# A change to a kernel

A Trainium2 kernel in raw Bass. Each change is traced through the code before it is run; then its result is given, and at the end why.

## The inputs

From the reference program:

~~~python
D_MODEL = 1024
BATCH = 1
SEQ = 256
DEPTH = 2
HEAD_DIM = 64
N_HEADS_DIFF = 4
N_HEADS_FOX = 4
N_HEADS_SB = 4
N_HEADS_DSA = 4
N_IDX_HEADS = 8
IDX_DIM = 64
TOPK_MAX = 256
ROPE_THETA = 500000.0
ROPE_DIM = HEAD_DIM // 4
Q_BLOCK = 128
D_FF = 2816
N_BRANCH = 4
NORM_EPS = 1e-6
SUBLN_EPS = 1e-5
W_DIFF = N_HEADS_DIFF * 2 * HEAD_DIM
W_FOX = N_HEADS_FOX * HEAD_DIM
W_SB = N_HEADS_SB * HEAD_DIM
W_DSA = N_HEADS_DSA * HEAD_DIM
IN_SPLITS = (
    W_DIFF, W_DIFF, W_DIFF,
    W_FOX, W_FOX, W_FOX, N_HEADS_FOX,
    W_SB, W_SB, W_SB,
    W_DSA, W_DSA, W_DSA, N_IDX_HEADS * IDX_DIM, IDX_DIM, N_IDX_HEADS,
)
IN_WIDTH = sum(IN_SPLITS)
DEPTH_2 = 1
CTX_LEN = 256
GRID_W = 64
H_A = 4
DK_A = 128
DV_A = 128
C_A = H_A * DV_A
SHORT_CONV = 5
CHUNK = 64
H_B = 8
N_B = 64
C_B = H_B * N_B
LORA_W = 64
LORA_A = 64
LORA_G = 128
A_COLS = 4 * C_A + 4 * H_A
B_COLS = 3 * C_B + 2 * LORA_W + 2 * LORA_A + LORA_G
IN_COLS = A_COLS + B_COLS + 2 * D_MODEL
N_GROUPS = 4
TOP_K = 2
def setup_inputs(seed=0):
    out = dict(first_inputs(seed))
    for name, value in second_inputs(seed + 1).items():
        if name != "x":
            out[name + "_2"] = value
    return out
def setup_inputs(seed=0):
    import zlib
    import numpy as np
    out = dict(_drawn_inputs(seed))
    spreads = {}
    factors = {'ffn1_norm': 3.379,
     'mix_norm': 2.924,
     'lam_q2': 7.79,
     'lam_k2': 3.192,
     'diff_gain': 5.582,
     'b_gate': 8.0,
     'ffn2_norm': 4.225,
     'ada_b_2': 5.162,
     'norm_mix_g_2': 3.646,
     'gdn_a_log_2': 3.123,
     'gdn_onorm_g_2': 7.61,
     'rwkv_w2_2': 6.528,
     'rwkv_a0_2': 8.0,
     'rwkv_k_k_2': 35.024,
     'rwkv_k_a_2': 4.048,
     'rwkv_lnx_g_2': 64.0,
     'rwkv_lnx_b_2': 64.0,
     'router_grp_b_2': 200.0,
     'router_exp_b_2': 56.832,
     'c_ctx_2': 4.399,
     'norm_ffn_g_2': 8.0,
     'router_grp_2': 4.484,
     'router_exp_2': 4.494,
     'moe_w_gate_2': 4.345,
     'moe_w_up_2': 4.003,
     'moe_w_down_2': 4.021}
    for name, (base, spread) in spreads.items():
        noise = np.random.default_rng([zlib.crc32(name.encode()), seed]).standard_normal(out[name].shape)
        drawn = base * np.exp(spread * noise) if base else spread * noise
        out[name] = __import__('jax').numpy.asarray(drawn.astype(out[name].dtype))
    for name, factor in factors.items():
        out[name] = (out[name] * factor).astype(out[name].dtype)
    return out
~~~

## The kernel

This version passes the check below. Parts that the changes do not touch are left out, as marked.

~~~python
import math
from contextlib import ExitStack
import numpy as np
import concourse.bass as bass
from concourse import mybir
F32 = mybir.dt.float32
F32R = mybir.dt.float32r
I32 = mybir.dt.int32
ALU = mybir.AluOpType
ACT = mybir.ActivationFunctionType
AXX = mybir.AxisListType.X
T = 256
DM = 1024
KD = 8
# ... lines 15 to 26 left out
C_I64, C_P64, C_Q64, C_L64 = 2690, 2754, 3010, 3138
C_SEL = 3906
NC = 3908
def constants():
    j = np.arange(128)[:, None]
    t = np.arange(128)[None, :]
    one = np.ones((128, 128))
# ... lines 34 to 42 left out
    same = j // 64 == t // 64
    put(C_RW, -DECAY * same * ((j < t) - 0.5), -DECAY * same * ((j <= t) - 0.5),
        -DECAY * same * ((j > t) - 0.5), -DECAY * same * ((j >= t) - 0.5))
    j64, t64 = j % 64, t[:, 0:64]
    put(C_I64, j64 == t64)
    put(C_P64, j64 < t64, j64 <= t64, j64 > t64, j64 >= t64)
    put(C_Q64, j64 >= t64, j64 <= t64)
    for k in range(6):
        b = 1 << k
        m = (j64 // (2 * b) == t64 // (2 * b)) & (j64 % (2 * b) < b) & (t64 % (2 * b) >= b)
        put(C_L64 + 64 * k, m)
        put(C_L64 + 64 * (6 + k), (t64 // (2 * b) == j64 // (2 * b)) & (t64 % (2 * b) < b) & (j64 % (2 * b) >= b))
    put(C_IND, (j // 64) == np.arange(2)[None, :])
    put(C_NUM, t + 0 * j)
# ... lines 57 to 69 stand in the diff
    gdn_rows="kb k_dec", inv_0="inv_own", rw_v="bt kt pr bon e1l both yb_v").items() for name in names.split()}
class Counts:
    def __init__(self, nc, stack, known):
        self.nc, self.stack, self.known = nc, stack, known
        self.sems, self.n, self.value = {}, {}, {}
    def sem(self, name):
        name = SHARED.get(name, name)
        if name not in self.sems:
            self.sems[name] = self.stack.enter_context(self.nc.semaphore("s_" + name))
        return self.sems[name]
    def did(self, name, *key, by=1):
        count = SHARED.get(name, name)
        self.n[count] = self.n.get(count, 0) + by
        self.value[(name, *key)] = self.n[count]
        return self.sem(name), by
    def at(self, name, *key):
        return self.sem(name), self.known[(name, *key)] if self.known else 1
# ... lines 87 to 90 left out
        self.engine, self.seen = engine, {}
    def wait_ge(self, sem, value):
        if self.seen.get(id(sem), 0) < value:
            self.engine.wait_ge(sem, value)
            self.seen[id(sem)] = value
NL = 2
NSLOT = 3
SEG = dict(aq=0, ak=512, av=1024, bq=1536, bk=1792, bv=2048, bf=2304, cq=2308, ck=2564, cv=2820,
# ... lines 99 to 102 left out
K_SEGS = [("aq", 512, 0), ("ak", 512, 512), ("bq", 256, 1024), ("bk", 256, 1280), ("bf", 4, 1536),
          ("cq", 256, 1540), ("ck", 256, 1796), ("dq", 256, 2052), ("dk", 256, 2308),
# ... lines 105 to 109 left out
TILES = dict(aq=0, ak=4, bq=8, bk=10, cq=12, ck=14, dq=16, dk=18, diq=20, dik=24)
# ... lines 111 to 115 left out
A_Z, A_AB, B_0, G_0 = 1536, 2048, 2064, 3984
# ... lines 117 to 171 left out
def program(nc, A, out, known):
    stack = ExitStack()
    with stack:
        counts = Counts(nc, stack, known)
        did, at, upto = counts.did, counts.at, counts.upto
        PE, DV, AC, PO, SP = (Queue(x) for x in (nc.tensor, nc.vector, nc.scalar, nc.gpsimd, nc.sync))
        V, S, P, M = nc.vector, nc.scalar, nc.gpsimd, nc.tensor
# ... lines 179 to 185 left out
        SM = sb("SM", O_SM, [1300])
# ... lines 187 to 193 left out
        def bank(product, *readers, among=every_bank):
            n = bank_at.get(among, 0)
            b = among[n % len(among)]
            bank_at[among] = n + 1
            for mark in bank_free[b]:
                PE.wait_ge(*at(*mark))
            bank_free[b] = readers
            bank_of[product] = b
            return PS[b]
        def ps_of(*product):
            return PS[bank_of[product]]
# ... lines 205 to 212 left out
        def cst(col, n=128):
            return CST[:, col:col + n]
        ident, ones = cst(C_ID), cst(C_ONE)
# ... lines 216 to 219 left out
        def mm(o, lhsT, rhs, start, stop):
            return M.matmul(o, lhsT, rhs, start=start, stop=stop, skip_group_check=True)
# ... lines 222 to 233 left out
        def job(key, fill, free):
            job_no[key] = len(jobs)
            jobs.append((fill, free))
# ... lines 237 to 242 left out
        def fill_k(w, k0, nk, c0, nc_):
            def f(slot):
                v = slot[:, 0:nk * nc_].rearrange("p (k n) -> p k n", k=nk)
                return [(v, rows(w)[:, k0:k0 + nk, c0:c0 + nc_])]
            return f
# ... lines 248 to 266 left out
        def jobs_ffn(f, wgu, wd):
            for j in range(11):
                job(("gu", f, j), fill_gu(wgu, 256 * j), ("low", f"f{f}", 2 * j + (1 if f else 2)))
                i = ada_at(f, 2 * j)
                if i is not None:
                    job(("ada", i), fill_k(A["ada_w_2"][0], 0, KD, 512 * i, 512), ("ada", i))
            for g in range(2):
                for i, (k0, nk) in enumerate(((0, 8), (8, 8), (16, 6))):
                    job(("down", f, 3 * g + i), fill_k(wd, k0, nk, 512 * g, 512),
                        ("low", f"f{f}", 22 + 2 * (3 * g + i) + (1 if f else 2)))
        for l in range(NL):
            jobs_ffn(2 * l, A["ffn1_w_gu"][l], A["ffn1_w_down"][l])
            for i, (a, b) in enumerate(GROUPS):
                job(("in", l, i), fill_k(A["w_in"][l], 0, KD, a, b - a), ("low", f"p{l}", 2 * i + 1))
            for i in range(8):
                job(("gate", l, i), fill_k(A["w_gate"][l], 0, KD, 512 * i, 512), ("gate", l, 4 * i + 3))
            job(("br_bc", l), fill_two(l), ("branch", l, 1, 7))
            job(("br_d", l), fill_k(A["w_br_d"][l], 0, 2, 0, DM), ("branch", l, 3, 7))
            job(("br_a", l), fill_k(A["w_br_a"][l], 0, 4, 0, DM), ("low", f"b{l}", 1))
            for g in range(2):
                job(("out", l, g), fill_k(A["w_out"][l], 0, KD, 512 * g, 512), ("low", f"b{l}", 3 + 2 * g))
            jobs_ffn(2 * l + 1, A["ffn2_w_gu"][l], A["ffn2_w_down"][l])
        w2in = A["w_in_2"][0]
# ... lines 290 to 296 stand in the diff
                ("shift", min(4 * i + 3, 14)))
        job(("o", 0), fill_k(A["w_o_a_2"][0], 0, 4, 0, DM), ("merge", 0, 7))
        for i in range(2):
            for u in range(2):
                job(("mgate", i, u), fill_k(w2in, 0, KD, G_0 + 1024 * i + 512 * u, 512), ("mgate", i, 4 * u + 3))
        job(("o", 1), fill_k(A["w_o_b_2"][0], 0, 4, 0, DM), ("merge", 1, 7))
        for u in range(2):
            job(("out2", u), fill_k(A["w_out_2"][0], 0, KD, 512 * u, 512), ("out2", 4 * u + 3))
        pairs = [(("e", 0), ("e", 1))]
        pairs += [(("e", e), ("e", e + 1), ("d", e - 2)) for e in range(2, 32, 2)] + [(("d", 30),)]
        PAIRS = [x for step in pairs for x in step]
        first_expert = len(jobs)
        def slot_of(*key):
            return RB[:, job_no[key] % NSLOT, :]
# ... lines 311 to 321 left out
        class Stream:
# ... lines 323 to 329 left out
            def high(self, upto_half):
                while self.high_at < min(upto_half, len(self.halves)):
# ... lines 332 to 336 left out
                    S.activation(self.pair(h)[0], of(slot_of(*key)), ACT.Copy).then_inc(*did("high", *mark))
                    self.high_at += 1
            def low(self, upto_half):
                while self.low_at < min(upto_half, len(self.halves)):
# ... lines 341 to 344 left out
                    V.tensor_tensor(lo, of(slot_of(*key)), hi.bitcast(F32), ALU.subtract).then_inc(*did("low", *mark))
                    self.low_at += 1
        class Split:
            def __init__(self, name, stream, halves, parted=0):
                self.name, self.stream, self.base, self.parted = name, stream, len(stream.halves), parted
                stream.halves += [((name, h), half) for h, half in enumerate(halves)]
# ... lines 351 to 357 left out
            def first(self, part):
                PE.wait_ge(*at("low", self.name, part))
                return self.stream.pair(self.base + part)
# ... lines 361 to 416 left out
        def turn(product, readers, src, among=every_bank):
            ps = bank(product, *readers, among=among)
            for i, s in enumerate(src):
                ins = M.transpose(ps[0:s.shape[1], 128 * i:128 * i + s.shape[0]], s,
                                  ident[0:s.shape[0], 0:s.shape[0]])
# ... lines 422 to 433 left out
        def enter_dve():
# ... lines 435 to 441 left out
            V.memset(EPS[:, 1:2], 1e-5).then_inc(*did("eps"))
# ... lines 443 to 446 left out
        def lam_pe():
            ps = bank(("lam",), ("nlam", 1))
            PE.wait_ge(*at("lam_diff", 1))
            mm(ps[:, 0:2], ones[0:1, :], SM[0:1, 24:26], True, True).then_inc(*did("lam"))
        def late_act():
            AC.wait_ge(*at("lam_dot"))
            S.activation(SM[0:1, 20:24], LS, ACT.Exp).then_inc(*did("lam_exp"))
        def sine_act(i):
            AC.wait_ge(*at("angle", i))
            S.activation((SIN, COS)[i], RR, ACT.Sin).then_inc(*did("sine", i))
        def late_dve():
# ... lines 458 to 462 left out
            for l in range(NL):
                for i in range(2):
                    V.tensor_tensor_reduce(lw[0:1, 2 * l + i, :], LAMR[0:1, 4 * i + l, :], LAMR[0:1, 4 * i + 2 + l, :],
                                           1.0, 0.0, ALU.mult, ALU.add,
                                           LS[:, 2 * l + i:2 * l + i + 1]).then_inc(*did("lam_dot"))
            DV.wait_ge(*at("lam_exp"))
            for l in range(NL):
                V.tensor_tensor(SM[0:1, 24 + l:25 + l], SM[0:1, 20 + 2 * l:21 + 2 * l],
                                SM[0:1, 21 + 2 * l:22 + 2 * l], ALU.subtract).then_inc(*did("lam_diff", l))
        def lam_dve():
            DV.wait_ge(*at("lam"))
            ps = ps_of("lam")
            for l in range(NL):
# ... lines 476 to 478 left out
                V.tensor_scalar(NLAM[:, l:l + 1], LAM[:, l:l + 1], -1.0, None, ALU.mult).then_inc(*did("nlam", l))
        def angle_dve(part):
            if part == 0:
                V.tensor_copy(POS, POSI).then_inc(*did("v"))
                DV.wait_ge(*upto("v"))
            for i in range(8 if part == 0 else 0):
# ... lines 485 to 489 left out
            for j, shift in ((part, 0.25 * part),):
# ... lines 491 to 493 left out
                V.tensor_scalar(RR, ANG, 1.0 / TWO_PI, shift, ALU.mult, ALU.add).then_inc(*did("v"))
# ... lines 495 to 505 left out
                V.tensor_scalar(RR, RR, 2.0 * math.pi * shift, 3.14159, ALU.add, ALU.min).then_inc(*did("v"))
                DV.wait_ge(*upto("v"))
                V.tensor_scalar(RR, RR, -3.14159, None, ALU.max).then_inc(*did("angle", j))
# ... lines 509 to 514 left out
        def root_act(st, n, scale, eps, dst):
            AC.wait_ge(*at("sum", st))
            AC.wait_ge(*at("eps"))
            S.activation(dst, ps_of("sum", st)[:, 0:n], ACT.Sqrt, bias=eps, scale=scale).then_inc(*did("root", st))
# ... lines 519 to 559 left out
        def ffn(f, ws, head, then):
# ... lines 561 to 565 left out
            def tensor():
# ... lines 567 to 584 left out
                for g2 in range(2):
                    bs = [bank(("down", f, 3 * g2 + 2, i // 2, i % 2), ("added", f, 4 * g2 + i)) for i in range(4)]
                    for j, (k0, nk) in enumerate(((0, 8), (8, 8), (16, 6))):
                        for half in range(2):
                            hi, lo = ws.weights(22 + 2 * (3 * g2 + j) + half)
                            for i in range(2):
                                for k in range(nk):
                                    PE.wait_ge(*at("hid_low", f, k0 + k))
                                    ins = mm3(bs[2 * half + i][:, 0:T],
                                              (hi[:, k, 128 * i:128 * i + 128], lo[:, k, 128 * i:128 * i + 128]),
                                              (hh[:, k0 + k, :], hl[:, k0 + k, :]), k0 + k == 0, k0 + k == NFF - 1)
                                ins.then_inc(*did("down", f, 3 * g2 + j, half, i))
            def ada_pe(i, before):
                if i is not None:
                    sv = slot_of("ada", i).rearrange("p (k n) -> p k n", k=KD)
# ... lines 600 to 613 left out
            def ada_dve(i, before):
# ... lines 615 to 619 left out
                if before is not None:
                    DV.wait_ge(*at("turned", "ada", before))
                    V.tensor_tensor(MOD[:, 4 * before:4 * before + 4, :], ps_of("turned", "ada", before)[:, 0:8].rearrange(
                        "p (c s) -> p c s", s=2), VEC[:, 2, 4 * before:4 * before + 4].unsqueeze(2).broadcast_to([128, 4, 2]),
                        ALU.add).then_inc(*did("mod", before))
# ... lines 625 to 654 left out
            def vector():
# ... lines 656 to 680 left out
                for g2 in range(2):
                    for j in range(3):
                        for half in range(2):
# ... lines 684 to 686 left out
                            if j == 2:
                                for i in range(2):
                                    c = 4 * g2 + 2 * half + i
                                    DV.wait_ge(*at("down", f, 3 * g2 + 2, half, i))
# ... lines 691 to 727 left out
        def project(l, PQK, VN, TMP, forget, ws, head):
            SPB, FX, FA, FE, _ = forget
            st, g, xh, xl = f"p{l}", R_MX + 8 * l, head.xh, head.xl
            by_row = SM[:, 596:598]
# ... lines 732 to 739 left out
            def tensor():
                for gi, (a, bnd) in enumerate(GROUPS):
                    n = bnd - a
                    bs = [bank(("proj", l, gi, 1, t), (("seg_v", "seg_a")[t], l, gi)) for t in range(2)]
                    for half in range(2):
# ... lines 745 to 754 left out
                        ins.then_inc(*did("proj", l, gi, half))
# ... lines 756 to 763 left out
            def scalar():
                ws.high(3)
                root_act(st, T, 1.0 / DM, EPS[:, 0:1], RST)
                for gi in range(len(GROUPS)):
                    ws.high(min(2 * gi + 5, 2 * len(GROUPS)))
                    AC.wait_ge(*at("proj", l, gi, 1))
                    AC.wait_ge(*at("by_row", l))
# ... lines 771 to 774 left out
                    if gi == 5:
                        AC.wait_ge(*at("f_in", l))
# ... lines 777 to 781 left out
            def vector():
# ... lines 783 to 789 left out
                ins.then_inc(*did("by_row", l))
                DV.wait_ge(*at("by_row", l))
                for gi in range(len(GROUPS)):
# ... lines 793 to 798 left out
                    if gi == 4:
# ... lines 800 to 802 left out
                        V.tensor_tensor(FX, f, BF[:, 4 * l:4 * l + 4].unsqueeze(1).broadcast_to([128, 2, 4]),
                                        ALU.add).then_inc(*did("f_in", l))
                    if gi == 6:
# ... lines 806 to 808 left out
                        V.tensor_tensor(SPB, FX, FE, ALU.add).then_inc(*did("soft_f", l))
# ... lines 810 to 834 left out
        def attend(l, PQK, SG, VN, YT, ST, forget):
# ... lines 836 to 839 left out
            SPB, _, _, _, CQ = forget
# ... lines 841 to 882 left out
            def third_pe(c):
                sv = slot_of("br_bc", l)[:, 2048:4096].rearrange("p (k n) -> p k n", k=2)
# ... lines 885 to 895 left out
            def tensor():
# ... lines 897 to 902 left out
                PE.wait_ge(*at("dup", l))
                turn(("turned", l, "ik"), [("qk_v", l, 24)], [DUP[:, t, :] for t in range(2)])
                ps = bank(("cum", l), ("cq", l))
                PE.wait_ge(*at("soft_f", l))
                mm(ps[:, 0:4], cst(C_TRI1), SPB[:, 0, :], True, True)
                mm(ps[:, 4:8], ones, SPB[:, 0, :], True, False)
                mm(ps[:, 4:8], cst(C_TRI1), SPB[:, 1, :], False, True).then_inc(*did("cum", l))
# ... lines 910 to 913 left out
                for kind, h, phase in order:
                    if kind == "third":
                        third_pe(h)
                    elif kind == "gate":
                        i, j = divmod(h, 4)
                        sv = slot_of("gate", l, i).rearrange("p (k n) -> p k n", k=KD)
# ... lines 920 to 963 left out
                    elif kind == "c" and phase == 2:
# ... lines 965 to 969 left out
                        mm(ps[:, 256:384], cst(C_NGE), X[:, 256:384], True, True).then_inc(*did("after", l, h))
# ... lines 971 to 977 left out
            def scalar():
# ... lines 979 to 984 left out
                AC.wait_ge(*at("iw", l))
# ... lines 986 to 1028 left out
            def vector():
# ... lines 1030 to 1033 left out
                ins.then_inc(*did("dup", l))
                V.tensor_copy(IW, PQK[:, :, AT["diw"]:AT["diw"] + 8]).then_inc(*did("iw", l))
# ... lines 1036 to 1042 left out
                DV.wait_ge(*at("cum", l))
                V.tensor_scalar(ST[:, 32:40], ps_of("cum", l)[:, 0:8], -1.0, None, ALU.mult).then_inc(*did("cq", l))
                DV.wait_ge(*at("cq", l))
# ... lines 1046 to 1066 left out
                        V.tensor_tensor(Z, Z, ps_of("after", l, h)[:, 0:384], ALU.add).then_inc(*did("stuck_in", l, h))
# ... lines 1068 to 1071 left out
            def soften(kind, h):
                mask = SC if kind == "d" else caus
                cq = CQ[:, :, h] if kind == "b" else None
                nu = 2 if kind == "a" else 1
                for u in range(nu):
# ... lines 1077 to 1087 left out
                    else:
                        V.tensor_tensor(mx, mx, cq, ALU.add).then_inc(*did("v"))
                        DV.wait_ge(*upto("v"))
                        V.tensor_tensor(nm, cq, mx, ALU.subtract).then_inc(*did("less_max", l, kind, h, u))
# ... lines 1092 to 1160 left out
        def branches(l, SG, YT, ws, then):
# ... lines 1162 to 1165 left out
            def tensor():
                for br, y0, nk in BEHIND:
                    if br:
                        job_ = ("br_bc", l) if br == 1 else ("br_d", l)
                        sv = slot_of(*job_)[:, 0:2048].rearrange("p (k n) -> p k n", k=2)
# ... lines 1171 to 1268 left out
        def uT(k, n=2):
            return H[:, 0:n, k * T:(k + 1) * T]
        def uTok(k, t):
            return (HA, HB)[t // 2][:, k, 128 * (t % 2):128 * (t % 2) + 128]
# ... lines 1273 to 1275 left out
            def area(col, *dims):
                return view(ar, col, *dims)
# ... lines 1278 to 1302 left out
        def modulate(area, head):
# ... lines 1304 to 1316 left out
            def scalar():
# ... lines 1318 to 1328 left out
                AC.wait_ge(*at("scl"))
# ... lines 1330 to 1337 left out
            def vector():
# ... lines 1339 to 1347 left out
                ins.then_inc(*did("scl"))
# ... lines 1349 to 1380 left out
        HALVES = ((slice(0, 64), slice(64, 128)), (slice(64, 128), slice(0, 64)))
# ... lines 1382 to 1390 left out
        class Inverse64:
# ... lines 1392 to 1394 left out
            def masked(self, lev):
                if self.d is not None:
                    return self.Am, self.AT, cst(C_L64 + 64 * (6 * self.d + lev), 64).unsqueeze(1).broadcast_to([128, 4, 64])
                both = cst(C_L64, 768).rearrange("p (e l n) -> p e l n", e=2, l=6)[:, :, lev, :]
# ... lines 1399 to 1405 left out
            def base_dve(self):
                DV.wait_ge(*at("level_a", *self.tag, 0))
                V.tensor_tensor(self.Mb, self.Am, cst(C_I64, 64).unsqueeze(1).broadcast_to([128, 4, 64]),
                                ALU.add).then_inc(*did("inv_t", *self.tag, 0))
            def base_pe(self, banks):
# ... lines 1411 to 1413 left out
                for c in range(4):
                    for own, other in HALVES:
                        mm(ps[own, 64 * c:64 * c + 64], self.Mb[own, c, :], cst(C_I64, 64)[own, :], True, True)
                        ins = mm(pt[other, 64 * c:64 * c + 64], cst(C_I64, 64)[own, :], self.Mb[own, c, :], True, True)
# ... lines 1418 to 1464 left out
                    V.tensor_tensor(self.TX[:, 0], self.TX[:, 0], ps_of("more", *self.tag, lev)[:, 0:256].rearrange(
                        "p (c n) -> p c n", c=4), ALU.add).then_inc(*did("inv", *self.tag, lev))
# ... lines 1467 to 1471 left out
        def gdn_order():
            order = []
            for n in range(0, 8, 2):
# ... lines 1475 to 1481 left out
                order += [("decay", n, 0), ("decay", n + 1, 0)] if n > 3 else []
# ... lines 1483 to 1491 left out
                order += [("mid", n, 4), ("scale", n + 1, 1)]
                order += [("wide", n + 3, 0)] if n < 6 else []
                order += [("more", n, 4)]
                order += [("form", n + 3, 0)] if n < 6 else []
                order += [("mid", n, 5), ("more", n, 5)]
            return order + [("out", 5, 0), ("state", 5, 0), ("apply", 6, 0), ("apply", 7, 0)]
        U0 = 9216
        def gdn(area):
            QT, KT, KP, VP = area(0, 4, T), area(1024, 4, 2 * T), area(3072, 8, 2, 128), area(5120, 8, 2, 128)
            ZN, OA = area(7168, 4, 256), area(8192, 4, 256)
            PAD = [area(U0 + 520 * i, 520).rearrange("p (s n) -> p s n", s=2) for i in range(3)]
# ... lines 1503 to 1509 stand in the diff
            def streams(n):
                return 1 if n < 4 else 2
            def by_chunks(name, n, mark, pair):
                for half in range(2):
                    ps = bank(("turned", name, n, half), (mark, n, half))
                    for k in range(4):
                        for (own, _), src in zip(HALVES, pair):
                            at_ = 64 * (4 * half + k)
                            ins = mm(ps[own, 128 * k:128 * k + 128], src[:, at_:at_ + 64], ident, True, True)
                    ins.then_inc(*did("turned", name, n, half))
            def conv_pe():
                for n in range(13):
                    un, tk, tv = n - 3, n - 4, n - 1
# ... lines 1523 to 1534 stand in the diff
                        ns = streams(n)
                        sv = slot_of("qkv", i).rearrange("p (k n) -> p k n", k=KD)
                        PE.wait_ge(*landed("qkv", i))
                        ps = bank(("conv", n), ("padded", n))
                        for k in range(KD):
                            PE.wait_ge(*at("u_a", 0, k))
                            ins = mm(ps[:, 0:T * ns].rearrange("p (s n) -> p s n", s=ns), sv[:, k, 128 * j:128 * j + 128],
                                     uT(k, ns), k == 0, k == KD - 1)
                        ins.then_inc(*did("conv", n))
                    if 0 <= un < 8:
# ... lines 1545 to 1564 left out
            def z_pe(t, q):
# ... lines 1566 to 1569 left out
                sv, ps = slot_of("z").rearrange("p (k c e n) -> p k e c n", k=KD, c=2, e=2), ps_of("z", t)
                for k in range(KD):
                    for p, (own, _) in enumerate(HALVES):
                        ins = mm(ps[own, 256 * q:256 * q + 256].rearrange("p (c n) -> p c n", c=2),
                                 uTok(k, t)[:, 64 * q:64 * q + 64], sv[:, k, p], k == 0, k == KD - 1)
# ... lines 1575 to 1580 left out
            def conv_act():
                AC.wait_ge(*at("pad_zero", 2))
                for n in range(13):
# ... lines 1584 to 1588 left out
                    if n == 5:
                        AC.wait_ge(*at("g_in"))
                        S.activation(BE, ps_of("ab")[:, 0:64].rearrange("p (t n) -> p t n", t=4)[:, :, 8:16],
# ... lines 1592 to 1604 left out
                    if tk in (5, 7):
                        for half in range(2):
                            AC.wait_ge(*at("turned", "k", tk, half))
                            S.activation(KP[:, 4 * half:4 * half + 4, (tk - 5) // 2, :], heads4(ps_of("turned", "k", tk, half)),
                                         ACT.Copy).then_inc(*did("k_rows", tk, half))
                    if tv in (9, 11):
                        for half in range(2):
                            AC.wait_ge(*at("turned", "v", tv, half))
                            S.activation(VP[:, 4 * half:4 * half + 4, (tv - 9) // 2, :], heads4(ps_of("turned", "v", tv, half)),
                                         ACT.Copy).then_inc(*did("v_rows", tv, half))
                    if n < 12:
                        ns = streams(n)
                        AC.wait_ge(*at("conv", n))
                        if n >= 3:
                            AC.wait_ge(*at("taps", n - 3))
                        S.activation(PAD[n % 3][:, 0:ns, 2:258], ps_of("conv", n)[:, 0:T * ns].rearrange(
# ... lines 1621 to 1629 left out
                            AC.wait_ge(*at("turned", "v", 9, 1))
                        S.activation(out_of(n).rearrange("p (s n) -> p s n", s=streams(n)), ACC[n % 3][:, 0:streams(n), :],
                                     ACT.Silu).then_inc(*did("conv_silu", n))
            def conv_dve():
                for n in range(12):
                    un = n - 3
                    if n == 9:
                        gates_dve()
                    if n == 10:
                        sums_dve()
                    if n == 11:
# ... lines 1641 to 1646 stand in the diff
                        V.tensor_tensor(GX, AB[:, :, 0:8], DTB.unsqueeze(1).broadcast_to([128, 4, 8]), ALU.add).then_inc(
                            *did("g_in"))
                    if n == 6:
                        DV.wait_ge(*at("g_log"))
                        V.scalar_tensor_tensor(out=GA, in0=GX, scalar=0.0, in1=GA, op0=ALU.max, op1=ALU.add).then_inc(
                            *did("v"))
                        DV.wait_ge(*upto("v"))
                        V.scalar_tensor_tensor(out=GG, in0=GA, scalar=-1.0, in1=ALOG.unsqueeze(1).broadcast_to([128, 4, 8]),
                                               op0=ALU.mult, op1=ALU.mult).then_inc(*did("decay"))
                    if n < 12:
# ... lines 1657 to 1680 left out
            def conv_pool():
# ... lines 1682 to 1684 left out
                P.dma_start(ONG, A["gdn_onorm_g_2"][0].partition_broadcast(128)).then_inc(*did("onorm", by=16))
# ... lines 1686 to 1715 left out
            def incl(e):
                return cst(C_P64 + 64 + 128 * (1 - e), 64)
            def columns(x):
                return [(c, p, own) for c in range(x) for p, (own, _) in enumerate(HALVES)]
            def chunk(u, e):
                return slice(64 * u.k[e], 64 * u.k[e] + 64)
            def gates_pe():
                PE.wait_ge(*at("decay"))
# ... lines 1724 to 1726 left out
                for q in range(2):
                    rows_q = HALVES[q][0]
                    for p, (own, _) in enumerate(HALVES):
                        o_ = bs[q][own, 0:64].rearrange("p (i s o e c) -> p e o i s c", i=2, s=4, o=2, e=2)
                        for s in range(4):
                            for e in range(2):
                                ins = mm(o_[:, e, q if e else 1 - q, :, s, :], ident[rows_q, rows_q],
                                         gb[rows_q, p, 1 - e, :, token_tile(1 - e, s), :], True, True)
                    ins.then_inc(*did("re_gate", q))
            def sums_pe():
# ... lines 1737 to 1739 left out
                for e in range(2):
                    for p, (own, _) in enumerate(HALVES):
                        for i, m in enumerate((incl(e), cst(C_P64 + 128 * e, 64))):
# ... lines 1743 to 1773 left out
            def wide_pe(u):
# ... lines 1775 to 1779 left out
                for c, p, own in columns(4):
                    rows_ = slice(0, 128) if u.lat else own
# ... lines 1782 to 1784 left out
            def form_pe(u):
                ps = bank(("kk", u.n), ("qk_dec", u.n) if u.lat else ("neg_a", u.n), among=others if u.n > 1 else every_bank)
                PE.wait_ge(*at("unit_k", 7))
                for c, p, own in columns(4):
# ... lines 1789 to 1793 left out
            def wide_dve(u):
# ... lines 1795 to 1801 left out
                for p, (own, _) in enumerate(HALVES):
                    rows_ = own if u.lat else slice(0, 128)
# ... lines 1804 to 1824 left out
            def form_pool(u):
                strict = cst(C_P64, 256).rearrange("p (e i n) -> p e i n", e=2, i=2)[:, :, 0, :].unsqueeze(2).broadcast_to(
# ... lines 1827 to 1834 left out
                if u.lat:
                    PO.wait_ge(*at("exp_g", u.n))
                    d4 = u.D.rearrange("p (e c) n -> p e c n", e=2)
                    P.tensor_tensor(d4, d4, cst(C_Q64, 128).rearrange("p (e n) -> p e n", e=2).unsqueeze(2).broadcast_to(
# ... lines 1839 to 1861 left out
            def scale_pool(u, e):
# ... lines 1863 to 1867 left out
                c2 = slice(2 * e, 2 * e + 2)
# ... lines 1869 to 1873 left out
            def apply_pe(u):
# ... lines 1875 to 1877 left out
                for c, p, own in columns(4):
# ... lines 1879 to 1887 left out
            def new_pe(u):
# ... lines 1889 to 1891 left out
                for c, p, own in columns(4):
                    ins = mm(ps[own, 128 * c:128 * c + 128], u.TX[own, 0, c, :], u.VB[own, c, :], c == 0, u.n == 0)
                if u.n:
                    PE.wait_ge(*at("kb_neg", u.n, 1))
                    PE.wait_ge(*at("s", u.n - 1))
                    for c, p, own in columns(4):
# ... lines 1898 to 1904 left out
            def out_pe(u):
# ... lines 1906 to 1908 left out
                for c, p, own in columns(4):
                    mm(ps[own, 128 * c:128 * c + 128], u.QE[:, p, c, :], S8[:, c, p, :], c == 0, False)
                for c, p, own in columns(4):
# ... lines 1912 to 1924 left out
            def state_pe(u):
                bs = [bank(("state", u.n, p), ("s", u.n), among=others) for p in range(2)]
                PE.wait_ge(*at("v_out", u.n))
                for c, p, own in columns(4):
# ... lines 1929 to 2033 left out
            def tail_act(x):
# ... lines 2035 to 2037 left out
                if x == 6:
                    AC.wait_ge(*at("o_square"))
# ... lines 2040 to 2052 left out
            def squares():
# ... lines 2054 to 2056 left out
                V.tensor_reduce(SS, q8, AXX, ALU.add).then_inc(*did("o_square"))
            def gated():
# ... lines 2059 to 2065 left out
                V.tensor_tensor(o8, o8, ONG.unsqueeze(1).broadcast_to([128, 8, 128]), ALU.mult).then_inc(*did("v"))
                DV.wait_ge(*upto("v"))
                V.tensor_tensor(OA, OA, ZN, ALU.mult).then_inc(*did("o_gated"))
# ... lines 2069 to 2107 left out
        def rwkv(area, tail_pe, tail_act, tail_dve):
# ... lines 2109 to 2126 left out
            def shifted(n):
# ... lines 2128 to 2130 left out
            def shift_pe():
                for n in range(16):
                    tail_pe(n)
                    i, j = divmod(n, 4)
                    if n < 15:
                        nc_ = 512 if i < 3 else 384
                        sv = slot_of("rkv", i)[:, 0:KD * nc_].rearrange("p (k n) -> p k n", k=KD)
# ... lines 2138 to 2143 left out
                        ins.then_inc(*did("shift", n))
                    if 6 <= n < 10:
# ... lines 2146 to 2148 left out
                        PE.wait_ge(*at("blk"))
                        mm(ps[:, :], BLK, KKS[:, kj % 2, :], True, True).then_inc(*did("sum", f"kk{kj}"))
                    if n == 9:
                        PE.wait_ge(*at("o_gated"))
# ... lines 2153 to 2168 left out
            def shift_act():
                AC.wait_ge(*at("shift_zero", 2))
                for n in range(15):
                    tail_act(n)
                    i, j = divmod(n, 4)
                    if n == 14:
                        AC.wait_ge(*upto("low_rank"))
                        AC.wait_ge(*at("shift", 13))
# ... lines 2177 to 2193 left out
                    if n < 15:
                        pd, ps = PAD[n % 3], ps_of("shift", n)
                        AC.wait_ge(*at("shift", n))
# ... lines 2197 to 2207 left out
            def shift_dve():
# ... lines 2209 to 2213 left out
                ins.then_inc(*did("blk"))
                for n in range(15):
                    tail_dve(n)
                    i, j = divmod(n, 4)
                    if n == 13:
                        DV.wait_ge(*upto("low_rank"))
                        DV.wait_ge(*at("shift", 13))
# ... lines 2221 to 2248 left out
            def shift_pool():
# ... lines 2250 to 2260 left out
                for n in range(15):
# ... lines 2262 to 2267 left out
                    if n == 13:
                        PO.wait_ge(*upto("low_rank"))
                        PO.wait_ge(*at("shift", 13))
# ... lines 2271 to 2314 left out
            def pairs_pe(what, i, x):
                u = units[i]
                if what == "merge0":
                    sv = slot_of("o", 0).rearrange("p (k n) -> p k n", k=4)
# ... lines 2319 to 2323 left out
                    ins.then_inc(*did("merge", 0, i))
                elif what == "gate0":
                    sv = slot_of("mgate", 0, i // 4).rearrange("p (k n) -> p k n", k=KD)
                    if x == 0:
                        PE.wait_ge(*landed("mgate", 0, i // 4))
# ... lines 2329 to 2332 left out
                    if x:
                        ins.then_inc(*did("mgate", 0, i))
# ... lines 2335 to 2466 left out
            def gate1_pe(c, banks):
                sv = slot_of("mgate", 1, c // 4).rearrange("p (k n) -> p k n", k=KD)
                PE.wait_ge(*landed("mgate", 1, c // 4))
# ... lines 2470 to 2472 left out
                ins.then_inc(*did("mgate", 1, c))
            def gate1_act(c):
                AC.wait_ge(*at("mgate", 1, c))
                S.activation(SG1[c], ps_of("mgate", 1, c)[:, 0:T], ACT.Sigmoid).then_inc(*did("mgated", 1, c))
            def scan_act():
                for what, i, x in (piece for together in order for piece in together):
                    u = units[i]
                    if what == "merge0":
                        AC.wait_ge(*at("merge", 0, i))
                        if i > 1:
                            AC.wait_ge(*at("weighed_b", 0, i - 2))
                        S.activation(YBR[i % 2], ps_of("merge", 0, i)[:, 0:T], ACT.Copy).then_inc(*did("yb", 0, i))
                    elif what == "gate0" and x:
                        AC.wait_ge(*at("mgate", 0, i))
                        if i > 1:
                            AC.wait_ge(*at("weighed_b", 0, i - 2))
                        S.activation(SGB[i % 2], ps_of("mgate", 0, i)[:, 0:T], ACT.Sigmoid).then_inc(*did("mgated", 0, i))
# ... lines 2490 to 2664 left out
        def merge(area, Y0, SG1, gate1_pe, gate1_act):
# ... lines 2666 to 2676 left out
            def tensor():
# ... lines 2678 to 2680 left out
                ins.then_inc(*did("shifted"))
# ... lines 2682 to 2685 left out
                for t in LAT:
# ... lines 2687 to 2691 left out
                    ins.then_inc(*did("glo", t))
# ... lines 2693 to 2702 left out
                sv = slot_of("o", 1).rearrange("p (k n) -> p k n", k=4)
                PE.wait_ge(*landed("o", 1))
                for c in range(KD):
# ... lines 2706 to 2708 left out
                    ins.then_inc(*did("merge", 1, c))
                for c in range(KD):
                    sv = slot_of("out2", c // 4).rearrange("p (k n) -> p k n", k=KD)
                    PE.wait_ge(*landed("out2", c // 4))
# ... lines 2713 to 2716 left out
                    ins.then_inc(*did("out2", c))
# ... lines 2718 to 2733 left out
            def vector():
# ... lines 2735 to 2746 left out
                DV.wait_ge(*at("shifted"))
                V.tensor_tensor(RTB, RTB, ps_of("shifted")[:, 0:36], ALU.add).then_inc(*did("rt_bias"))
# ... lines 2749 to 2764 left out
                for t in LAT:
                    DV.wait_ge(*at("glo", t))
                    V.tensor_tensor(YA[:, 2 * t:2 * t + 2, :], YA[:, 2 * t:2 * t + 2, :], ps_of("glo", t).rearrange(
                        "p (k n) -> p k n", k=2), ALU.mult).then_inc(*did("ya_gated", t))
                for c in range(KD):
                    DV.wait_ge(*at("merge", 1, c))
                    DV.wait_ge(*at("mgated", 1, c))
                    V.tensor_tensor(SG1[c], ps_of("merge", 1, c)[:, 0:T], SG1[c], ALU.mult).then_inc(*did("yb_v", c))
                    DV.wait_ge(*at("yb_v", c))
                    V.tensor_tensor(Y0[c], Y0[c], SG1[c], ALU.add).then_inc(*did("summed", c))
                for c in range(KD):
                    DV.wait_ge(*at("out2", c))
                    V.scalar_tensor_tensor(out=XT[:, c, :], in0=ps_of("out2", c)[:, 0:T], scalar=MOD[:, 16 + c, 0:1],
                                           in1=XT[:, c, :], op0=ALU.mult, op1=ALU.add).then_inc(*did("mixed2", c))
# ... lines 2779 to 2787 left out
            route = Route()
# ... lines 2789 to 2826 left out
        class Route:
            def __init__(self):
                ar = sb("AR3", STAGE, [5376])
                def area(col, *dims):
                    return view(ar, col, *dims)
# ... lines 2832 to 2857 left out
            def pe(self, c):
# ... lines 2859 to 2875 left out
                if c == KD - 1:
                    ins.then_inc(*did("route"))
            def act(self):
# ... lines 2879 to 2884 left out
                AC.wait_ge(*at("route"))
# ... lines 2886 to 2891 left out
            def places_pe(self):
# ... lines 2893 to 2899 left out
                mm(ps[:, 8:12], ones, sel[:, 1, :], False, True).then_inc(*did("ranks"))
# ... lines 2901 to 2931 left out
            def places_dve(self):
# ... lines 2933 to 2947 left out
                    V.scalar_tensor_tensor(out=LO[:, t, :], in0=ps_of("route")[:, 36 * t:36 * t + 36],
                                           scalar=self.rs[:, t:t + 1], in1=RTB, op0=ALU.mult, op1=ALU.add).then_inc(
                        *did("logits", t))
# ... lines 2951 to 2965 left out
                DV.wait_ge(*at("ranks"))
# ... lines 2967 to 3048 left out
        def gathered(area, route):
# ... lines 3050 to 3057 left out
            def tensor():
# ... lines 3059 to 3063 left out
                ins.then_inc(*did("cw"))
# ... lines 3065 to 3068 left out
                for what, e in order:
                    g, q = e // 8, e % 4
                    if what == "up":
                        ps = bank(("up", "g", e), ("h_scaled", e), among=work)
                        for half in range(2):
# ... lines 3074 to 3081 left out
                            ins.then_inc(*did("eg", e, half))
# ... lines 3083 to 3088 left out
                    elif what == "down":
# ... lines 3090 to 3101 left out
                        ins.then_inc(*did("ed", e))
                PE.wait_ge(*at("back", 2))
                for c in range(KD):
# ... lines 3105 to 3110 left out
                    ins.then_inc(*did("spread", c))
# ... lines 3112 to 3114 left out
            def scalar():
# ... lines 3116 to 3119 left out
                for what, e in order:
                    q = e % 4
                    if what == "up":
# ... lines 3123 to 3125 left out
                        AC.wait_ge(*at("eg", e, 1))
                        S.activation(S1[:, q, :], ps_of("up", "g", e)[:, 0:T], ACT.Silu).then_inc(*did("h_silu", e))
                    elif what == "turn":
                        if e >= 4:
                            AC.wait_ge(*at("ed", e - 4))
# ... lines 3131 to 3134 left out
                    elif what == "keep":
                        AC.wait_ge(*at("ed", 8 * e + 7))
# ... lines 3137 to 3140 left out
            def vector():
                DV.wait_ge(*at("cw"))
                V.tensor_copy(CW, ps_of("cw")[:, 0:32].rearrange("p (g e) -> p g e", g=4)).then_inc(*did("cw_out"))
# ... lines 3144 to 3165 left out
                for c in range(KD):
                    DV.wait_ge(*at("spread", c))
                    V.scalar_tensor_tensor(out=XT[:, c, :], in0=ps_of("spread", c)[:, 0:T], scalar=MOD[:, 40 + c, 0:1],
                                           in1=XT[:, c, :], op0=ALU.mult, op1=ALU.add).then_inc(*did("moe_in", c))
# ... lines 3170 to 3174 left out
        def dense(area, cmb):
# ... lines 3176 to 3193 left out
            def tensor():
# ... lines 3195 to 3203 left out
                for kind, e in PAIRS:
                    if kind == "e":
                        pc = bank(("wide_c", e), ("c_scaled", e, 1), among=work)
                        mm(pc[:, 0:T], ident[0:32, e:e + 1].broadcast_to([32, 128]), cbT[0:32, :], True, True).then_inc(
                            *did("wide_c", e))
                        for i in range(2):
# ... lines 3210 to 3215 left out
                            ins.then_inc(*did("dg", e, i))
                        continue
                    for x in (e, e + 1):
# ... lines 3219 to 3227 left out
                        ins.then_inc(*did("dd", x))
                for c in range(KD):
                    end.pe(c)
            def scalar():
# ... lines 3232 to 3240 left out
                for kind, e in PAIRS:
                    for i in range(2):
                        if kind == "e":
# ... lines 3244 to 3247 left out
                            AC.wait_ge(*at("dg", e, i))
                            S.activation(S1[:, j, :], ps_of("up", "d", e, i)[:, 0:T], ACT.Silu).then_inc(*did("d_silu", e, i))
                            if e >= 4:
                                AC.wait_ge(*at("dd", e - 4))
# ... lines 3252 to 3256 left out
            def vector():
# ... lines 3258 to 3267 left out
                for kind, e in PAIRS:
                    for i in range(2):
                        if kind == "e":
# ... lines 3271 to 3276 left out
                            DV.wait_ge(*at("wide_c", e))
                            V.tensor_tensor(S1[:, j, :], S1[:, j, :], ps_of("wide_c", e)[:, 0:T], ALU.mult).then_inc(
# ... lines 3279 to 3284 left out
                DV.wait_ge(*at("dd", 31))
# ... lines 3286 to 3415 left out
~~~

## The check

Each version is built for the chip and then run in the instruction-level simulator with its race detector on. The run must end, and the outputs must be finite and agree with the reference within bounds. A version can fail by a data race, a semaphore race, a deadlock, NaN or inf, wrong values, a read of memory that it has not written, or a refusal by the build. The simulator fills memory that was never written with NaN and refuses most reads of bytes that still belong to an earlier tile. The race detector takes semaphore waits and drains, with what follows from them, as order. Queue order serves between TensorE's matmuls and transposes, except in the row-tile case below; on another engine it does not order a compute instruction's write after an earlier compute instruction's read, whatever the distance. It also counts as data races, when nothing orders them, two engines on one PSUM bank and 32-partition quadrant, reads included; two matmuls from different row tiles of one tiling mode into one bank and quadrant; and two Pool instructions in which different Q7 cores both read or both write the same 16 partitions, the cores being counted from each operand's start partition. A wait on an engine's compute instruction covers its earlier compute instructions. Most reads of SBUF or PSUM bytes last written under another tensor's name are refused, padding included.

## Change 1, to the kernel above

~~~diff
--- before.py
+++ after.py
@@ -57,13 +57,13 @@
     put(C_SEL, (j % 32) == np.arange(2)[None, :])
     return out
 SHARED = {name: sem for sem, names in dict(
-    pe_once="lam cum ab route ranks cw glo wide_c spread shifted", eg="dg", ed="dd", columns="merge mgate out2 conv shift z",
+    pe_once="lam cum ab ab_parts route ranks cw glo wide_c spread shifted", eg="dg", ed="dd", columns="merge mgate out2 conv shift z",
     rw_in="w_in ic_in cums bon_in k_in", gdn_in="re_gate cumg wide_g kk kb_t",
     act_once="lam_exp sine f_log g_log beta group_exp expert_exp spread_root lnx_root o_root sil w2 low_act xd_high",
     rows="k_rows v_rows rv_rows o_rows u_rows back ob b_rows k_rows_r", h_high="d_high yk_high", h_silu="d_silu",
     padded="shift_pad", conv_silu="z_silu", copied_a="out_a x_in_a ctx_a", part_high="m_high y_high",
     gdn_exp="exp_c exp_d exp_g exp_tot", gdn_copy="kb_neg v_out", merge_a="yb mgated", rw_act="w_sig ic exps",
-    dve_once="lam_dot lam_diff nlam angle by_row dup f_in soft_f iw cq eps blk decay g_in mod scl o_square o_gated "
+    dve_once="ab_rows lam_dot lam_diff nlam angle by_row dup f_in soft_f iw cq eps blk decay g_in mod scl o_square o_gated "
              "renorm_sq lnx_square a2 logits group_in expert_in combined rank known chosen cw_out cb_t xd_low rt_bias rt_w rstd_x grouped",
     copied_v="x_in ctx_v out_v vec", h_low="d_low", h_scaled="c_scaled d_scaled", part_low="m_low y_low", taps="moved",
     unit_k="unit_kk kk_in", gdn_v="neg_a beta_g cumg_out qk_dec q_dec g64 d_in", pad_zero="shift_zero g2 sil_zero", gdn_mask="masked_e masked_l",
@@ -290,7 +290,7 @@
         for i in range(3):
             job(("qkv", i), fill_k(w2in, 0, KD, 512 * i, 512), ("conv", 4 * i + 3))
             if i == 0:
-                job(("ab",), fill_k(w2in, 0, KD, A_AB, 16), ("ab",))
+                job(("ab",), fill_k(w2in, 0, KD, A_AB, 32), ("ab_parts",))
         job(("z",), fill_k(w2in, 0, KD, A_Z, 512), ("z", 1))
         for i in range(4):
             job(("rkv", i), fill_k(w2in, 0, KD, B_0 + 512 * i, 512 if i < 3 else 384),
@@ -1503,7 +1503,7 @@
             ACC = [area(U0 + 1560 + 512 * i, 2, T) for i in range(3)]
             VTT, L2S, L2R = area(U0 + 3100, 2, 512), area(U0 + 4200, 2, 512), area(U0 + 5300, 2, 512)
             GX, GA, GG, BE = (SM[:, 1076 + 32 * i:1108 + 32 * i].rearrange("p (t n) -> p t n", t=4) for i in range(4))
-            ONG = area(28032, 128)
+            ONG, ABR = area(28032, 128), area(25856, 512)
             def out_of(n):
                 i, j = divmod(n, 4)
                 return (QT[:, j, :], KT[:, j, :], VTT[:, j % 2, :])[i]
@@ -1523,12 +1523,22 @@
                     if n == 4:
                         for k in range(KD):
                             PE.wait_ge(*at("u_a", 1, k))
-                        sv = slot_of("ab")[:, 0:KD * 16].rearrange("p (k n) -> p k n", k=KD)
+                        sv = slot_of("ab")[:, 0:KD * 32].rearrange("p (k n) -> p k n", k=KD)
                         PE.wait_ge(*landed("ab"))
+                        ps = bank(("ab_parts",), ("ab_rows",))
+                        for half in range(2):
+                            for q in range(4):
+                                k = 4 * half + q
+                                ins = mm(ps[32 * q:32 * q + 32, :].rearrange("p (s n) -> p s n", s=2),
+                                         sv[:, k, :], uT(k), half == 0, half == 1)
+                        ins.then_inc(*did("ab_parts"))
+                    if n == 5:
                         ps = bank(("ab",), ("beta",))
+                        PE.wait_ge(*at("ab_rows"))
                         for t in range(4):
-                            for k in range(KD):
-                                ins = mm(ps[:, 16 * t:16 * t + 16], uTok(k, t), sv[:, k, :], k == 0, k == KD - 1)
+                            for odd in range(2):
+                                ins = mm(ps[:, 16 * t:16 * t + 16], ABR[:, 128 * t:128 * t + 128], cst(C_I64 + 32 * odd, 16),
+                                         odd == 0, odd == 1)
                         ins.then_inc(*did("ab"))
                     if n < 12:
                         i, j = divmod(n, 4)
@@ -1641,6 +1651,9 @@
                         scales_dve()
                         for u in steps[0:2]:
                             wide_dve(u)
+                    if n == 4:
+                        DV.wait_ge(*at("ab_parts"))
+                        V.tensor_copy(ABR, ps_of("ab_parts")).then_inc(*did("ab_rows"))
                     if n == 5:
                         AB = ps_of("ab")[:, 0:64].rearrange("p (t n) -> p t n", t=4)
                         DV.wait_ge(*at("ab"))
~~~

### Trace

1. Hunks in order.
   - `SHARED`: `ab_parts` joins semaphore `pe_once`, and `ab_rows` joins `dve_once`.
   - Job `("ab",)`: 32 columns from 2048 instead of 16. Its freeing mark becomes `("ab_parts",)`.
   - `ABR = area(25856, 512)`: a new 512-column view of the arena.
   - `conv_pe`: at n == 4, eight matmuls go into a new bank `ab_parts` at partitions 32q. At n == 5, eight matmuls from `ABR` go into bank `ab`.
   - `conv_dve`: at n == 4, a copy of `ab_parts` to `ABR`.

2. Weight load. `fill_k` takes `slot[:, 0:nk * nc_]` = 8·32 = 256 columns, seen as (k, n) with n = 32. The reader uses `[:, 0:KD * 32]` with the same split. Columns 2048..2079 run 16 past `B_0` = 2064, into real B weights. `G_0` = 3984 lies further on in the same matrix, so the access is in bounds and the extra 16 columns are finite.

3. Is the slot freed too early? Only the n == 4 matmuls read `slot_of("ab")` now. The n == 5 matmuls read `ABR` and `CST`. The mark `ab_parts` sits on the last matmul (half 1, q 3), and a wait on it covers the earlier ones. This closes.

4. First-stage matmuls, by hand.
   - half 0, q 0: k = 0, lhsT `sv[:, 0, :]` is 128×32, rhs `uT(0)` is 128×2×256, output partitions 0..31 × 512 columns, start True.
   - half 0, q 3: k = 3, output partitions 96..127, start True.
   - half 1, q 0: k = 4, start False, stop True.
   - half 1, q 3: k = 7.

   All eight k are covered once. 512 fp32 columns are exactly one bank. The contraction is 128 rows and the output start is 0/32/64/96, the column-tile starts that the Trainium skill's TensorE page allows.

5. Does the start of q = 1 wipe the partial sum of q = 0? The Trainium skill's PSUM page makes the zero region the bank × the quadrants written, and clears bits only. Each q writes exactly one 32-partition quadrant, so its start clears only its own bits. Half 1 then finds its bits set and adds. Closed.

6. Is there a TensorE race in that bank? All eight use rows 0..127, one row tile. They differ only in column tile, and the two writes to each quadrant are in queue order, which serves here. Closed.

7. Inputs. `uT(k)` reads both streams. Stream 1 is waited for at n == 4 by `at("u_a", 1, k)` for every k. Stream 0 was waited for by the conv at n = 0, `at("u_a", 0, k)`, on the same engine. The previous form read `uTok`, from `HA`/`HB` by t // 2. The column order s·256 + n equals 128·t + token when stream is t // 2, which is what `uTok` indexes. The lines defining `HA`, `HB` and `H` are left out, but conv reads `uT(k, ns)` as the same activations.

8. Copy. `DV.wait_ge(*at("ab_parts"))`, then `tensor_copy(ABR, ps_of("ab_parts"))`: 128×512 fp32 from PSUM to SBUF on VectorE, legal. The key `("ab_parts",)` matches between `bank` and `ps_of`. All 128 partitions were written (4 × 32), so no unwritten PSUM is read. The bank's reader mark `("ab_rows",)` is that copy, so the next user of the bank waits for it.

9. Second-stage arithmetic. `C_I64` holds j % 64 == column.
   - odd = 0 takes columns 0..15: ones at rows c and 64 + c, that is q = 0 and q = 2.
   - odd = 1 takes columns 32..47: ones at rows 32 + c and 96 + c, that is q = 1 and q = 3.

   The output for token tile t, column c is the sum over the four quadrants of row 32q + c, the full contraction over k. Rows 16..31 of each quadrant get weight 0 and are finite. lhsT `ABR[:, 128t:128t+128]` gives 128 token partitions. The result matches the old `ab` layout, 16t..16t+15, which `AB` and the `beta` activation read.

10. Flags there: t = 1 with start True clears bits over the whole bank, but t = 0 is already complete, and data is not cleared. Closed.

11. Could PE and VectorE wait on each other?
    - PE n = 5 waits for `ab_rows`, issued near the top of VectorE's n = 4.
    - That needs VectorE's n = 3 done and `ab_parts`, from PE n = 4. By the printed `un = n - 3`, work of n = 3 concerns un = 0, whose PE part is at PE n = 3.
    - VectorE n = 5 waits for `ab`, issued at the top of PE n = 5 before conv 5.
    - ACT n = 5 waits for `g_in`, which follows.

    No printed line makes VectorE n ≤ 3 need PE n = 5. No cycle.

12. Bank rotation moves by one extra bank between n = 4 and n = 5. `bank` records readers for whichever bank it gives, so safety follows. For deadlock, `ab_parts` is read at VectorE n = 4 and `ab` at n = 5, soon after production. The length of `every_bank` and some intermediate `bank` calls are left out; no printed hold spans long enough to close a cycle.

13. Semaphores. `ab_parts` is raised by PE only, like `ab` and the rest of `pe_once`. `ab_rows` is raised by VectorE only, like the printed members of `dve_once`. Counts follow each engine's order, so no wait can be met by another engine's increment.

14. `ABR` placement: columns 25856..26367.
    - Printed neighbours: `L2R` ends at 9216 + 5300 + 1024 = 15540, and `ONG` starts at 28032. No printed buffer overlaps.
    - The unit buffers are left out. Printed unit work (`gates_dve`, `sums_dve`, `wide_dve`) starts at n = 9..11.
    - Those depend on `decay`, which VectorE issues after `g_in`, itself after `at("ab")`. So a later write there that follows `decay` is ordered after PE's last read of `ABR`.
    - The Pool body lines are left out and nothing printed puts a Pool write there at n = 4..5.

15. Is `ABR` read before it is written? PE's `PE.wait_ge(*at("ab_rows"))` precedes the first matmul on it, and the copy fills all 512 columns under the arena name. Closed.

16. Weighing: arithmetic, zero regions, waits and slot lifetime all close. The riskiest new access is PE's read of `ABR`, closed by `PE.wait_ge(*at("ab_rows"))`. The residue is the unseen layout around column 25856, where an overlap that nothing orders would show as a race. The forecast is a pass.

Verdict before the run: it passes the check (chance of passing: 77 in 100).

### Result

The version passed the check. It also gave the right result on a Trainium2 chip.

## Why change 1 passed

A near version failed with a data race:

~~~text
PsumBankConflict: PSUM bank conflict (core 0): PE WRITE(ps7) and the earlier PE WRITE(ps7) both use PSUM bank 7, partitions 0-31, and nothing orders them: the earlier instruction is PE instruction #9197 and engine PE is only synchronized with PE instructions through #9187. PSUM collision: two Tensor Engine matmuls from different row tiles (stationary operands at SBUF partitions 0 and 32, tiling mode 32x128) write the same PSUM bank quadrant (partitions 0-127 and 0-127) without ordering. The PE array runs different row tiles of one tiling mode concurrently; on trn2 this is NRT error 1004 (PSUM_COLLISION) at 4 or more fp32 columns per matmul and silently wrong sums at 1-2 columns.
[cut]
~~~

From that version to this one:

~~~diff
--- before.py
+++ after.py
@@ -291,5 +291,5 @@
             job(("qkv", i), fill_k(w2in, 0, KD, 512 * i, 512), ("conv", 4 * i + 3))
             if i == 0:
-                job(("ab",), fill_k(w2in, 0, KD, A_AB, 16), ("ab_parts",))
+                job(("ab",), fill_k(w2in, 0, KD, A_AB, 32), ("ab_parts",))
         job(("z",), fill_k(w2in, 0, KD, A_Z, 512), ("z", 1))
         for i in range(4):
@@ -1524,5 +1524,5 @@
                         for k in range(KD):
                             PE.wait_ge(*at("u_a", 1, k))
-                        sv = slot_of("ab")[:, 0:KD * 16].rearrange("p (k n) -> p k n", k=KD)
+                        sv = slot_of("ab")[:, 0:KD * 32].rearrange("p (k n) -> p k n", k=KD)
                         PE.wait_ge(*landed("ab"))
                         ps = bank(("ab_parts",), ("ab_rows",))
@@ -1530,6 +1530,6 @@
                             for q in range(4):
                                 k = 4 * half + q
-                                ins = mm(ps[32 * q:32 * q + 16, :].rearrange("p (s n) -> p s n", s=2), sv[:, k, :], uT(k),
-                                         half == 0, half == 1)
+                                ins = mm(ps[32 * q:32 * q + 32, :].rearrange("p (s n) -> p s n", s=2),
+                                         sv[:, k, :], uT(k), half == 0, half == 1)
                         ins.then_inc(*did("ab_parts"))
                     if n == 5:
@@ -1537,8 +1537,7 @@
                         PE.wait_ge(*at("ab_rows"))
                         for t in range(4):
-                            for q in range(4):
-                                part = slice(32 * q, 32 * q + 16)
-                                ins = mm(ps[:, 16 * t:16 * t + 16], ABR[part, 128 * t:128 * t + 128], ident[part, part],
-                                         q == 0, q == 3)
+                            for odd in range(2):
+                                ins = mm(ps[:, 16 * t:16 * t + 16], ABR[:, 128 * t:128 * t + 128], cst(C_I64 + 32 * odd, 16),
+                                         odd == 0, odd == 1)
                         ins.then_inc(*did("ab"))
                     if n < 12:
~~~

The riskiest place is the second-stage sum into bank `ab`, where the parts of one product meet in the same columns. Each call now takes `ABR[:, 128 * t:128 * t + 128]` as stationary operand: all 128 partitions, hence one row tile for both values of `odd`. Queue order then serves between them, as the check's statement says.

The near version summed with `ABR[part, ...]` and `ident[part, part]`, `part = slice(32 * q, 32 * q + 16)`. Its message names stationary operands at partitions 0 and 32, mode 32x128, both writing ps7 on partitions 0-127; the pair is likely q = 0 and q = 1 of one `t`. The skill's PSUM page and the message agree: different row tiles of one tiling mode may not write one bank and quadrant unordered.

Reading all 128 rows needs all of them written. Hence the 32-wide weights and `ps[32 * q:32 * q + 32, :]`: 4 × 32 = 128. With 16-wide parts, rows 16..31 of each quadrant would not be written by these matmuls, and the whole-bank copy would carry whatever stood there into the sum at weight 0, which hides a finite value but not a NaN or inf (not run). The extra 16 columns are real B weights, given weight 0 by `cst(C_I64 + 32 * odd, 16)`.

The first stage differs only in column tile and quadrant. The version also gave the right result on a chip.

The trace in hindsight. The forecast was right. Steps 8 and 9 decided it: 4 × 32 = 128 written partitions, and a selector that adds rows c and 64 + c, then 32 + c and 96 + c. The gap is that step 6 tests row tiles for the first stage only; step 10 tests only flags for the second stage, so the hazard that felled the near version was never raised there, though step 9's full-height operands remove it. Steps 7, 12 and 14 rested on left-out lines: the definitions of `HA`, `HB` and `H`, the length of `every_bank`, and the layout near column 25856. The pass settles these for the simulator's check; the right result on the chip is a separate observation.

To carry over. When partial products placed in 32-partition strips are summed by further matmuls into one PSUM bank, check the start partitions of the stationary operands: strips read separately are different row tiles and, when nothing orders them, collide, while one full-height operand needs every row written first.
